# A change to a kernel

A Trainium2 kernel in raw Bass. Each change is traced through the code before it is run; then its result is given, and at the end why.

## The inputs

From the reference program:

~~~python
D_MODEL = 1024
BATCH = 1
SEQ = 256
DEPTH = 2
N_META = 16
CHUNK = 128
RET_HEADS = 8
RET_DK = D_MODEL // (2 * RET_HEADS)
RET_DV = 2 * RET_DK
SB_HEADS = 8
SB_DH = D_MODEL // (2 * SB_HEADS)
D_FF = ((8 * D_MODEL // 3 + 255) // 256) * 256
ROPE_BASE = 10000.0
EPS = 1e-6
COL_SIZES = [RET_HEADS * RET_DK, RET_HEADS * RET_DK, RET_HEADS * RET_DV, RET_HEADS * RET_DV,
             SB_HEADS * SB_DH, SB_HEADS * SB_DH, SB_HEADS * SB_DH, D_MODEL, D_MODEL]
D_IN = int(sum(COL_SIZES))
SPLITS = [int(s) for s in np.cumsum(COL_SIZES)[:-1]]
kernel_name = "hybrid_retention_stickbreaking_macaron"
_drawn_inputs = setup_inputs
def setup_inputs(seed: int = 0) -> dict:
    key = jax.random.key(seed)
    ks = jax.random.split(key, 20)
    f32 = jnp.float32
    def w(k, shape, fan_in):
        return jax.random.normal(k, shape, f32) * fan_in ** -0.5
    def gain(k, shape):
        return 1.0 + 0.01 * jax.random.normal(k, shape, f32)
    return {
        "x": jax.random.normal(ks[0], (BATCH, SEQ, D_MODEL), f32),
        "meta": jax.random.normal(ks[1], (N_META, D_MODEL), f32),
        "ffn1_norm": gain(ks[2], (DEPTH, D_MODEL)),
        "ffn1_w_gu": w(ks[3], (DEPTH, D_MODEL, 2 * D_FF), D_MODEL),
        "ffn1_w_down": w(ks[4], (DEPTH, D_FF, D_MODEL), D_FF),
        "mix_norm": gain(ks[5], (DEPTH, D_MODEL)),
        "w_in": w(ks[6], (DEPTH, D_MODEL, D_IN), D_MODEL),
        "ret_gn": gain(ks[7], (DEPTH, RET_HEADS * RET_DV)),
        "w_ret_proj": w(ks[8], (DEPTH, RET_HEADS * RET_DV, D_MODEL), RET_HEADS * RET_DV),
        "w_sb_proj": w(ks[9], (DEPTH, SB_HEADS * SB_DH, D_MODEL), SB_HEADS * SB_DH),
        "w_out": w(ks[10], (DEPTH, D_MODEL, D_MODEL), D_MODEL),
        "ffn2_norm": gain(ks[11], (DEPTH, D_MODEL)),
        "ffn2_w_gu": w(ks[12], (DEPTH, D_MODEL, 2 * D_FF), D_MODEL),
        "ffn2_w_down": w(ks[13], (DEPTH, D_FF, D_MODEL), D_FF),
        "final_norm": gain(ks[14], (D_MODEL,)),
    }
def setup_inputs(seed=0):
    import zlib
    import numpy as np
    out = dict(_drawn_inputs(seed))
    spreads = {}
    factors = {'ffn1_norm': 7.91, 'mix_norm': 5.114, 'ret_gn': 8.0, 'ffn2_norm': 8.0, 'final_norm': 5.756}
    for name, (base, spread) in spreads.items():
        noise = np.random.default_rng([zlib.crc32(name.encode()), seed]).standard_normal(out[name].shape)
        drawn = base * np.exp(spread * noise) if base else spread * noise
        out[name] = __import__('jax').numpy.asarray(drawn.astype(out[name].dtype))
    for name, factor in factors.items():
        out[name] = (out[name] * factor).astype(out[name].dtype)
    return out
~~~

## The kernel

This version passes the check below. Parts that the changes do not touch are left out, as marked.

~~~python
from contextlib import ExitStack
import concourse.bass as bass
import numpy as np
from concourse import mybir
F32 = mybir.dt.float32
F32R = mybir.dt.float32r
ALU = mybir.AluOpType
ACT = mybir.ActivationFunctionType
P = 128
D = 1024
DEPTH = 2
N_META = 16
SEQ = 256
T = N_META + SEQ
HEADS = 8
DK = 64
DV = 128
D_FF = 2816
EPS = 1e-6
DC = D // P
FC = D_FF // P
ITERS = FC // 2
BLOCKS = 8
PIECE = BLOCKS * P
RING = 4
TOK = [(0, P), (P, P), (2 * P, T - 2 * P)]
TAIL, TAIL0 = T - 2 * P, 2 * P
TILES = TOK[:2]
SEG = [0, T]
SCORES = T + (T - P)
GU = 4 * ITERS
QUADS = 2
FFN = GU + QUADS * ITERS
U_Q, U_K, U_V, U_G, U_SK, U_SV, U_GB, U_Y = 0, 2, 4, 8, 12, 14, 22, 26
U_SQ = [16, 17]
U_GA = [18, 19, 20, 21]
W_IN_UNITS = [*range(12), 14, 15, 16, 17, 12, 13, *range(18, 26)]
Y_UNITS = [("r", 0), ("r", 1), ("r", 2), ("s", 0), ("s", 1), ("s", 2), ("r", 3), ("s", 3)]
Y_STEPS = [(j, kind, pr, half) for j, (kind, pr) in enumerate(Y_UNITS) for half in range(2 if kind == "r" else 1)]
Y_BANKS = [0, 2, 4]
S_Y = 2 * U_Y
S_OUT = S_Y + len(Y_STEPS)
MIX = S_OUT + 8
OUT_BANKS = [6, 4, 0, 2]
OUT_AFTER = [None, 5, 6, 7]
PER_LAYER = 2 * FFN + MIX
UNITS = U_Y - U_V + len(Y_UNITS)
PAIRS = DC // 2
ADDS = PAIRS - 1
RET0, SB0 = 24, 37
RET_TAIL, SB_TAIL = 20, 36
K_HI, K_HI_TURNED = [(10, 12), (26, 28)], [(11, 13), (30, 32)]
K_LO, K_LO_TURNED = [(14, 16), (28, 30)], [(16, 18), (36, 38)]
Q_HI, Q_LO = [(14, 15), (34, 40)], [(18, 20), (36, 42)]
NEG = -2.0 ** 100
GAINS = (3 * DEPTH + 1) * DC
HALF = PIECE // 2
WARM = 3
KEPT_MASKS = 3
OUT_TOK = [N_META, N_META + P]
C_COS, C_SIN, C_DECAY = 0, T, 2 * T
C_TAIL = C_DECAY + HEADS * T
C_ONES, C_IDENT, C_NEG, C_CUM, C_ALL, C_NEG_TAIL, C_CUM_TAIL, C_LAST = (P * i for i in range(8))
SQUARES = 8 * P
def trunk(nc, stream, h_in, gn_gains, tables, squares, h_out):
    with ExitStack() as ctx:
        def sb(name, shape, dt=F32):
            return ctx.enter_context(nc.sbuf_tensor(name, shape, dt))
        def sem(name):
            return ctx.enter_context(nc.semaphore(name))
        raw = sb("raw", [P, RING, PIECE])
        w_hi = sb("w_hi", [P, RING, PIECE], F32R)
# ... lines 73 to 80 left out
        RET_C, SB_C, MERGE_C = 0, 8, 12
# ... lines 82 to 111 left out
        ssq = sb("ssq", [P, 2, T])
# ... lines 113 to 134 left out
        bank = ctx.enter_context(nc.psum_tensor("bank", [P, 8, 512], F32))
# ... lines 136 to 140 left out
        def strided_pair(c, step, n):
            return bank67[:, c:c + 2 * step].rearrange("p (i q) -> p i q", i=2)[:, :, 0:n]
        def twice(ap, q0):
            return ap[:, q0:T].unsqueeze(1).to_broadcast([P, 2, T - q0])
        def pair(n, q0):
            return bank[:, n:n + 2, q0:T]
        def first_query(l):
            return N_META if l == DEPTH - 1 else 0
        def pair_of(keys, c):
            return keys[:, c * T:(c + 2) * T].rearrange("p (c t) -> p c t", t=T)
        def all_pairs(x):
            return x[:, :].rearrange("p (c t) -> p c t", t=T)
        def stack_chunk(branch, hd):
            return RET_C + hd if branch == 0 else SB_C + hd if hd < 4 else MERGE_C + hd - 2
        def stacks(g, branch, unit, rows, parity):
            c0 = stack_chunk(branch, 4 * unit)
            return g[rows:rows + DK, c0:c0 + 4, 0:TAIL0].rearrange("p (c i) t -> p c i t", i=2)[:, :, parity, :]
        def keys_of(keys, unit, rows):
            return pair_of(keys, 2 * unit)[rows:rows + DK, :, 0:TAIL0]
        def tail_keys(keys):
            return keys[:, :].rearrange("p (c t) -> p c t", t=T)[:, :, TAIL0:T].unsqueeze(2).to_broadcast([P, 4, HEADS, TAIL])
        def first_kept(u, qf):
            return 0 if U_K <= u < U_G or U_SK <= u < U_SV + 2 else qf
        def hidden_banks(f, it):
            return 4 * ((f + it) % 2)
        def down_banks(f, q):
            return 4 * ((f + q + 1) % 2)
        def unit_banks(u):
            return 4 + 2 * u if u < 2 else 2 * (u % 2)
        def sum_bank(f):
            return 3 + hidden_banks(f, 1)
        MIX_SUM_BANK = 3
        def squares_home(rnd, p):
            return sqh[:, :, :] if rnd or p == 1 else xg[:, p - 2, :, :]
        def evicted(l, u):
            return l * UNITS + (u - U_V + 1)
        def layers(layer):
            for l in range(DEPTH):
                layer(l)
        raw_ready = [sem(f"raw_ready{i}") for i in range(RING)]
        hi_ready, lo_ready, piece_done = sem("hi_ready"), sem("lo_ready"), sem("piece_done")
        gn_gains_in, table_in, squares_in = sem("gn_gains_in"), sem("table_in"), sem("squares_in")
        raw_first, hi_first, lo_first, x_half = sem("raw_first"), sem("hi_first"), sem("lo_first"), sem("x_half")
        h_loaded = [sem(f"h_loaded{p}") for p in range(PAIRS)]
        pads_ready, masks_ready, out_stored = sem("pads_ready"), sem("masks_ready"), sem("out_stored")
        gained, last_half, last_sq, last_sum, sums_done = (sem("gained"), sem("last_half"), sem("last_sq"),
                                                           sem("last_sum"), sem("sums_done"))
        turned, tok_ms, tok_rms, tok_r, out_ready = (sem("turned"), sem("tok_ms"), sem("tok_rms"), sem("tok_r"),
                                                     sem("out_ready"))
        out_halves = sem("out_halves")
        h_new, xh_ready, x_ready = sem("h_new"), sem("xh_ready"), sem("x_ready")
        sq_ready, ssq_added, ssq_joined, ssum_done = sem("sq_ready"), sem("ssq_added"), sem("ssq_joined"), sem("ssum_done")
# ... lines 193 to 195 left out
        unit_evicted, swapped, rot_cos, rot_sin, rotated = sem("unit_evicted"), sem("swapped"), sem("rot_cos"), sem("rot_sin"), sem("rotated")
# ... lines 197 to 219 left out
        def _(sp_):
            def load(j, n):
                sp_.dma_start(raw[:, j, :], stream[n]).then_inc(raw_ready[j], 16)
            def load_h(p):
                c0, c1 = GAINS + 2 * p * T, GAINS + 2 * (p + 1) * T
                sp_.dma_start(gain_h[:, c0:c1], h_in[:, c0:c1]).then_inc(h_loaded[p], 16)
            sp_.dma_start(raw[:, 0, 0:HALF], stream[0, :, 0:HALF]).then_inc(raw_first, 16)
            sp_.dma_start(raw[:, 0, HALF:], stream[0, :, HALF:]).then_inc(raw_ready[0], 16)
            load(1, 1)
            load_h(2)
            load_h(3)
            load(2, 2)
            load(3, 3)
            sp_.dma_start(square[:, :], squares[:, 0:C_NEG]).then_inc(squares_in, 16)
            sp_.dma_start(staged, squares[:, C_NEG:SQUARES]).then_inc(squares_in, 16)
            for j in range(RING):
                sp_.wait_ge(lo_ready, j + 1)
                load(j, RING + j)
            sp_.dma_start(table[:, :], tables).then_inc(table_in, 16)
            sp_.dma_start(gn_gain[:, :, :], gn_gains).then_inc(gn_gains_in, 16)
            with sp_.Fori(2, DEPTH * PER_LAYER // RING) as i:
                for j in range(RING):
                    sp_.wait_ge(lo_ready, i * RING + (j - RING + 1))
                    load(j, i * RING + j)
            sp_.wait_ge(out_ready, 1)
            sp_.dma_start(h_out[0:P, 0:4 * P], out_tok[:, 0, 0:4 * P]).then_inc(out_stored, 16)
            sp_.wait_ge(out_ready, 2)
            sp_.dma_start(h_out[P:2 * P, 0:4 * P], out_tok[:, 1, 0:4 * P]).then_inc(out_stored, 16)
            sp_.wait_ge(out_stored, 16 * 4)
        @block.gpsimd
        def _(pool):
            pool.memset(eps[:, :], EPS).then_inc(pads_ready, 1)
            pool.memset(rqz_tail[:, :, :, :], 0.0).then_inc(pads_ready, 1)
            pool.memset(sqz_tail[:, :, :, :], 0.0).then_inc(pads_ready, 1)
            pool.memset(sv_cols[:, :, :, :], 0.0).then_inc(pads_ready, 1)
            def add_squares(rnd, p):
                pool.wait_ge(sq_ready, rnd * PAIRS + (p + 1))
                if p > 1:
                    pool.wait_ge(ssq_added, rnd * ADDS + (p - 1))
                pool.tensor_tensor(ssq[:, :, :], ssq[:, :, :], squares_home(rnd, p), ALU.add).then_inc(ssq_added, 1)
            def layer(l):
                for i in range(3):
                    if i == 2:
                        place_queries(l)
                    for p in range(1, PAIRS):
                        add_squares(l * 3 + i, p)
                    pool.wait_ge(ssq_added, (l * 3 + i) * ADDS + ADDS)
                    pool.tensor_tensor(ssq[:, 0, :], ssq[:, 0, :], ssq[:, 1, :], ALU.add).then_inc(ssq_joined, 1)
            def place_keys(keys):
                pool.tensor_copy(key_tail.rearrange("p (c h t) -> p c h t", c=4, h=HEADS), tail_keys(keys)).then_inc(key_tail_ready, 1)
            def place_tail_queries(dst, queries, placed):
                pool.wait_ge(pads_ready, 3)
                for i, f0 in enumerate((0, DK)):
                    mm = pool.tensor_copy(dst[f0:f0 + DK, :, i, :], all_pairs(queries)[f0:f0 + DK, :, TAIL0:T])
                mm.then_inc(placed, 1)
            def place_queries(l):
                pool.wait_ge(ssum_done, l * 3 + 2)
                pool.wait_ge(rotated, l * U_V + U_V)
                place_keys(rk)
                pool.wait_ge(key_tail_ready, 2 * l + 1)
                place_tail_queries(rqz_tail, sk, rq_tail_in)
                pool.wait_ge(rq_tail_in, l + 1)
                pool.wait_ge(ret_tail_scores, l + 1)
                pool.wait_ge(unit_evicted, evicted(l, U_SK + 1))
                place_keys(sk)
                pool.wait_ge(key_tail_ready, 2 * l + 2)
                pool.wait_ge(unit_evicted, evicted(l, U_SQ[1]))
                place_tail_queries(sqz_tail, rk, sq_tail_in)
                pool.wait_ge(sq_tail_in, l + 1)
            layers(layer)
            add_squares(3 * DEPTH, 1)
            n = 3 * DEPTH * ADDS
            for i, part in enumerate((ssq[:, 1, :], sqh[:, 0, :], sqh[:, 1, :])):
                pool.wait_ge(ssq_added, n + i + 1)
                if i == 1:
                    pool.wait_ge(sq_ready, 3 * DEPTH * PAIRS + PAIRS - 1)
                pool.tensor_tensor(ssq[:, 0, N_META:T], ssq[:, 0, N_META:T], part[:, N_META:T], ALU.add).then_inc(ssq_added, 1)
        @block.scalar
        def _(eng):
            def raw_count(n, slot):
                return (n - slot) * (16 // RING) + 16
            def split_hi(n, slot, first=False):
                if not first:
                    eng.wait_ge(piece_done, n - (RING - 1))
                eng.wait_ge(raw_ready[slot], raw_count(n, slot))
                eng.activation(w_hi[:, slot, :], raw[:, slot, :], ACT.Copy).then_inc(hi_ready, 1)
            def hi_of_h(rnd, p, q0):
                for c in (2 * p, 2 * p + 1):
                    eng.activation(xh[:, c, q0:T], h[:, c, q0:T], ACT.Copy, scale=gain[:, rnd, c:c + 1]).then_inc(xh_ready, 1)
            def squares_of_h(rnd, p, q0):
                c = 2 * p
                if p == 0:
                    eng.activation(ssq[:, :, q0:T], h[:, 0:2, q0:T], ACT.Square).then_inc(sq_ready, 1)
                else:
                    if p > 1 and rnd:
                        eng.wait_ge(ssq_added, rnd * ADDS + (p - 1))
                    eng.activation(squares_home(rnd, p)[:, :, q0:T], h[:, c:c + 2, q0:T], ACT.Square).then_inc(sq_ready, 1)
            def take_h(rnd, p, q0, final=False):
                eng.wait_ge(h_new, (rnd - 1) * PAIRS + (p + 1))
                if not final:
                    hi_of_h(rnd, p, q0)
                if not final or p < PAIRS - 1:
                    squares_of_h(rnd, p, q0)
                    return
                for c in (DC - 2, DC - 1):
                    eng.wait_ge(h_new, rnd * PAIRS + (c - DC + 2))
                    eng.activation(last_squares[:, c - DC + 2, q0:T], h[:, c, q0:T], ACT.Square).then_inc(last_sq, 1)
            def rms(rnd, q0):
                eng.wait_ge(ms_ready, rnd + 1)
                eng.activation(r[:, q0:T], ms[:, q0:T], ACT.Sqrt).then_inc(rms_ready, 1)
            def ffn(l, f):
                fi = l * 2 + f
                off = 0 if f == 0 else FFN + MIX
                base = l * PER_LAYER + off
                last = first_query(l) > 0 and f == 1
                q0 = first_query(l) if f else 0
                def silu(it):
                    eng.wait_ge(gate_scaled, fi * ITERS + it + 1)
                    eng.activation(act[:, :, q0:T], scl[:, :, q0:T], ACT.Silu).then_inc(gate_act, 1)
                def hidden_hi(it):
                    eng.wait_ge(g_val, fi * ITERS + it + 1)
                    eng.activation(gh[:, bass.ds(it * 2, 2), q0:T], gv[:, :, q0:T], ACT.Copy).then_inc(gh_ready, 1)
                for j in range(4):
                    if j == 3:
                        rms(l * 3 + 2 * f, q0)
                        eng.preload_act_table_set("silu_and_others")
                    split_hi(base + (j + RING), (off + j) % RING)
                silu(0)
                hidden_hi(0)
                with eng.Fori(1, ITERS) as it:
                    for j in range(4):
                        split_hi(base + it * 4 + (j + RING), (off + j) % RING)
                        if j == 1:
                            silu(it)
                    hidden_hi(it)
                eng.preload_act_table_set("sqrt_and_others")
                for q in range(QUADS):
                    for c in range(ITERS):
                        s = GU + q * ITERS + c
                        if c >= ITERS - 2:
                            take_h(l * 3 + 2 * f + 1, 2 * q + c - (ITERS - 2), q0, final=last)
                        if not last or s + RING < FFN:
                            split_hi(base + (s + RING), (off + s) % RING)
            def mixer(l):
                base = l * PER_LAYER + FFN
                qf = first_query(l)
                for s in range(MIX):
                    if s >= S_OUT and s % 2:
                        take_h(l * 3 + 2, (s - S_OUT) // 2, qf)
                    split_hi(base + (s + RING), (FFN + s) % RING)
                    u = s // 2
                    if s == 2:
                        rms(l * 3 + 1, 0)
                    if s == 2 * U_V:
                        eng.preload_act_table_set("silu_and_others")
                    if s % 2 and u < U_V:
                        q0 = first_kept(u, qf)
                        if u > 1:
                            eng.wait_ge(rotated, l * U_V + u - 1)
                        for q in range(4):
                            a, b = 32 * q, 32 * (q ^ 1)
                            eng.activation(crossed[u % 2][b:b + 32, :, q0:T], bank[a:a + 32, unit_banks(u):unit_banks(u) + 2, q0:T],
                                           ACT.Copy).then_inc(swapped, 1)
                    k = s // 2 - 1 - U_SV
                    if s % 2 == 0 and 0 <= k < 2:
                        eng.wait_ge(v_turned, l * 6 + (4 + k + 1))
                        eng.activation(sv[:, 0:2, 256 * k:256 * k + 256],
# ... lines 387 to 456 left out
                    if S_Y <= s < S_OUT and Y_STEPS[s - S_Y][1] == "s":
                        k = Y_STEPS[s - S_Y][2]
                        eng.wait_ge(y_merged, l * PAIRS + (k + 1))
                        c = MERGE_C + 2 * k
                        eng.activation(gh[:, c:c + 2, qf:T], ga[:, 2 * k:2 * k + 2, qf:T], ACT.Copy).then_inc(yh_ready, 1)
                    if s == S_OUT - 1:
                        eng.preload_act_table_set("sqrt_and_others")
                    for branch, keys, queries in ((0, rk, sk), (1, sk, rk)):
                        for unit in range(2):
                            if s == K_HI[branch][unit]:
                                if branch == 0:
                                    eng.wait_ge(rotated, l * U_V + U_K + unit + 1)
                                else:
                                    eng.wait_ge(unit_evicted, evicted(l, U_SK + unit))
                                for i, f0 in enumerate((0, DK)):
                                    eng.activation(stacks(gh, branch, unit, f0, i), keys_of(keys, unit, f0), ACT.Copy).then_inc(k_hi, 1)
# ... lines 473 to 481 left out
                            if s == Q_HI[branch][unit]:
                                if branch == 0:
                                    eng.wait_ge(rotated, l * U_V + unit + 1)
                                else:
                                    eng.wait_ge(unit_evicted, evicted(l, U_SQ[unit]))
                                    eng.wait_ge(ret_scores, l * HEADS + 4 * (unit + 1))
                                for i, f0 in enumerate((0, DK)):
                                    eng.activation(qs[f0:f0 + DK, 2 * unit:2 * unit + 2, i, qf:T],
                                                   pair_of(queries, 2 * unit)[f0:f0 + DK, :, qf:T], ACT.Copy).then_inc(q_hi, 1)
            def layer(l):
                ffn(l, 0)
                mixer(l)
                ffn(l, 1)
# ... lines 495 to 497 left out
            eng.preload_act_table_set("sqrt_and_others")
            eng.wait_ge(raw_first, 16)
            eng.activation(w_hi[:, 0, 0:HALF], raw[:, 0, 0:HALF], ACT.Copy).then_inc(hi_first, 1)
            eng.wait_ge(h_loaded[0], 16)
            hi_of_h(0, 0, 0)
            eng.wait_ge(raw_ready[0], 16)
            eng.activation(w_hi[:, 0, HALF:], raw[:, 0, HALF:], ACT.Copy).then_inc(hi_ready, 1)
            eng.wait_ge(h_loaded[1], 16)
            hi_of_h(0, 1, 0)
            split_hi(1, 1, first=True)
            eng.wait_ge(h_loaded[2], 16)
            hi_of_h(0, 2, 0)
            eng.wait_ge(h_loaded[3], 16)
            hi_of_h(0, 3, 0)
            split_hi(2, 2, first=True)
            squares_of_h(0, 0, 0)
            squares_of_h(0, 1, 0)
            split_hi(3, 3, first=True)
            squares_of_h(0, 2, 0)
            squares_of_h(0, 3, 0)
            eng.wait_ge(pads_ready, 1)
            layers(layer)
            eng.wait_ge(tok_ms, 1)
            eng.activation(r[:, 0:2], ms[:, 0:2], ACT.Sqrt).then_inc(tok_rms, 1)
            for i in range(2):
                eng.wait_ge(tok_r, 1)
                eng.wait_ge(turned, 3 + i)
                eng.activation(out_tok[:, i, 4 * P:], bank[:, 2 * i + 1, :], ACT.Copy, scale=ms[:, i:i + 1]).then_inc(out_halves, 1)
                eng.wait_ge(out_halves, i + 1)
                eng.dma_start(h_out[i * P:(i + 1) * P, 4 * P:], out_tok[:, i, 4 * P:]).then_inc(out_stored, 16)
        @block.vector
        def _(eng):
            def split_lo(n, slot):
                eng.wait_ge(hi_ready, n + 1)
                eng.tensor_tensor(w_lo[:, slot, :], raw[:, slot, :], w_hi[:, slot, :].bitcast(F32),
                                  ALU.subtract).then_inc(lo_ready, 1)
            def lo_of_chunk(rnd, c, q0, done):
                eng.wait_ge(xh_ready, rnd * DC + (c + 1))
                eng.scalar_tensor_tensor(xl[:, c, q0:T], h[:, c, q0:T], gain[:, rnd, c:c + 1], xh[:, c, q0:T].bitcast(F32),
                                         ALU.mult, ALU.subtract).then_inc(done, 1)
            def lo_of_h(rnd, p, q0):
                lo_of_chunk(rnd, 2 * p, q0, x_half)
                lo_of_chunk(rnd, 2 * p + 1, q0, x_ready)
            def norm_factor(rnd, q0, b):
                eng.wait_ge(ssum_done, rnd + 1)
                eng.tensor_scalar(ms[:, q0:T], bank[:, b, q0:T], 1.0 / DC, EPS, ALU.mult, ALU.add).then_inc(ms_ready, 1)
                eng.wait_ge(rms_ready, rnd + 1)
                eng.reciprocal(r[:, q0:T], r[:, q0:T]).then_inc(r_ready, 1)
            def update_h(rnd, p, b, factor, q0, final=False):
                c = 2 * p
                eng.scalar_tensor_tensor(h[:, c:c + 2, q0:T], pair(b, q0), factor, h[:, c:c + 2, q0:T],
                                         ALU.mult, ALU.add).then_inc(h_new, 1)
                if final:
                    eng.wait_ge(h_new, (rnd - 1) * PAIRS + (p + 1))
                    gain_of(rnd, c)
                    gain_of(rnd, c + 1)
                else:
                    lo_of_h(rnd, p, q0)
            def gain_of(rnd, c):
                eng.tensor_scalar(hg[:, c, :], h[:, c, N_META:T], gain[:, rnd, c:c + 1], None, ALU.mult).then_inc(gained, 1)
            def last_pair(rnd, n):
                for i, c in enumerate((DC - 2, DC - 1)):
                    if i == 0:
                        eng.wait_ge(last_half, 1)
                    else:
                        eng.wait_ge(piece_done, n + 1)
                    eng.scalar_tensor_tensor(h[:, c, N_META:T], bank[:, 6 + i, N_META:T], 0.5, h[:, c, N_META:T],
                                             ALU.mult, ALU.add).then_inc(h_new, 1)
                    eng.wait_ge(h_new, (rnd - 1) * PAIRS + (PAIRS + i))
                    gain_of(rnd, c)
            def ffn(l, f):
                fi = l * 2 + f
                off = 0 if f == 0 else FFN + MIX
                base = l * PER_LAYER + off
                last = first_query(l) > 0 and f == 1
                q0 = first_query(l) if f else 0
                def gate_out(it, b):
                    eng.wait_ge(piece_done, base + it * 4 + 2)
                    eng.tensor_tensor(scl[:, :, q0:T], pair(b, q0), twice(r, q0), ALU.mult).then_inc(gate_scaled, 1)
                def up_out(it, b):
                    eng.wait_ge(gate_act, fi * ITERS + it + 1)
                    eng.wait_ge(g_ready, fi * ITERS + it + 1)
                    eng.wait_ge(piece_done, base + it * 4 + 4)
                    eng.tensor_tensor(gv[:, :, q0:T], pair(b + 2, q0), act[:, :, q0:T], ALU.mult).then_inc(up_gated, 1)
                def next_lo(it, j):
                    split_lo(base + it * 4 + (j + RING), (off + j) % RING)
                def hidden(it):
                    i = fi * ITERS + it
                    eng.wait_ge(up_gated, i + 1)
                    eng.tensor_tensor(gv[:, :, q0:T], gv[:, :, q0:T], twice(r, q0), ALU.mult).then_inc(g_val, 1)
                    eng.wait_ge(gh_ready, i + 1)
                    eng.tensor_tensor(gl[:, bass.ds(it * 2, 2), q0:T], gv[:, :, q0:T],
                                      gh[:, bass.ds(it * 2, 2), q0:T].bitcast(F32), ALU.subtract).then_inc(g_ready, 1)
                for j in range(3):
                    next_lo(0, j)
                norm_factor(l * 3 + 2 * f, q0, sum_bank(f))
                eng.wait_ge(r_ready, l * 3 + 2 * f + 1)
                gate_out(0, hidden_banks(f, 0))
                next_lo(0, 3)
                up_out(0, hidden_banks(f, 0))
                hidden(0)
                with eng.Fori(0, ITERS // 2) as two:
                    for k in (1, 2):
                        it, b = two * 2 + k, hidden_banks(f, k)
                        next_lo(it, 0)
                        gate_out(it, b)
                        next_lo(it, 1)
                        next_lo(it, 2)
                        up_out(it, b)
                        next_lo(it, 3)
                        hidden(it)
                for q in range(QUADS):
                    for c in range(ITERS):
                        s = GU + q * ITERS + c
                        if c >= ITERS - 2:
                            k = c - (ITERS - 2)
                            if last and s == FFN - 1:
                                last_pair(3 * DEPTH, base + s)
                                break
                            eng.wait_ge(piece_done, base + (s + 1))
                            update_h(l * 3 + 2 * f + 1, 2 * q + k, down_banks(f, q) + 2 * k, 0.5, q0, final=last)
                        for n in [] if s == FFN - 2 else [s - 1, s] if s == FFN - 1 else [s]:
                            if not last or n + RING < FFN:
                                split_lo(base + (n + RING), (off + n) % RING)
            def mixer(l):
# ... lines 623 to 626 left out
                def times_cos(u):
                    q0 = first_kept(u, qf)
                    eng.wait_ge(swapped, l * 4 * U_V + 4 * (u + 1))
                    if u > 1:
                        eng.wait_ge(rotated, l * U_V + u - 1)
                    eng.tensor_tensor(upright[u % 2][:, :, q0:T], pair(unit_banks(u), q0), twice(r_cos, q0), ALU.mult).then_inc(rot_cos, 1)
                def rotate(k):
                    q0 = first_kept(k, qf)
                    tk, uk = crossed[k % 2], upright[k % 2]
                    eng.tensor_tensor(tk[:, :, q0:T], tk[:, :, q0:T], twice(r_sin, q0), ALU.mult).then_inc(rot_sin, 1)
                    eng.wait_ge(rot_sin, l * U_V + (k + 1))
                    eng.wait_ge(rot_cos, l * U_V + (k + 1))
                    dst = pair_of(sk if k < U_K else rk, 2 * (k % U_K))
                    eng.tensor_tensor(dst[:, :, q0:T], uk[:, :, q0:T], tk[:, :, q0:T], ALU.add).then_inc(rotated, 1)
                for s in range(MIX):
# ... lines 642 to 705 left out
                    def merged_lo(k):
                        c = MERGE_C + 2 * k
                        eng.wait_ge(yh_ready, l * PAIRS + (k + 1))
                        eng.tensor_tensor(gl[:, c:c + 2, qf:T], ga[:, 2 * k:2 * k + 2, qf:T],
                                          gh[:, c:c + 2, qf:T].bitcast(F32), ALU.subtract).then_inc(y_ready, 1)
# ... lines 711 to 775 left out
                    if (s - RET0) % 2 == 1 and 0 <= hd < HEADS:
# ... lines 777 to 779 left out
                        eng.tensor_tensor(bank[:, 5, TAIL0:T], bank[:, 5, TAIL0:T], ro_tail[:, TAIL * hd:TAIL * hd + TAIL],
                                          ALU.add).then_inc(ret_o_joined, 1)
                    hd = (s - SB0 - 3) // 2
                    if (s - SB0) % 2 == 1 and 0 <= hd < HEADS:
# ... lines 784 to 787 left out
                        eng.tensor_tensor(bank[f0:f0 + DK, 7, TAIL0:T], bank[f0:f0 + DK, 7, TAIL0:T],
                                          so_tail[f0:f0 + DK, TAIL * hd:TAIL * hd + TAIL], ALU.add).then_inc(sbo_joined, 1)
                    for branch, keys, queries in ((0, rk, sk), (1, sk, rk)):
                        for unit in range(2):
# ... lines 792 to 806 left out
                    if s % 2 == 0 and 0 <= k < 4:
                        turned = bank[:, 4, :].rearrange("p (i m f) -> p i m f", i=2, m=2)
                        eng.wait_ge(v_turned, l * 6 + (k + 1))
                        if k:
                            eng.wait_ge(v_ready, l * 6 + k)
                        eng.tensor_reduce(vsum[:, 0:2, :], turned, mybir.AxisListType.X, ALU.add).then_inc(v_summed, 1)
                        if k == 3:
                            eng.tensor_reduce(vsum[:, 2, 0:1], bank[:, 5, 3 * P:4 * P], mybir.AxisListType.X, ALU.add).then_inc(v_summed, 1)
                        eng.wait_ge(v_summed, l * 5 + (k + 1))
                        eng.scalar_tensor_tensor(rv[:, 0:2, 256 * k:256 * k + 256].rearrange("p i (m f) -> p i m f", m=2),
                                                 vsum[:, 0:2, :].unsqueeze(3).to_broadcast([P, 2, 2, P]), -1.0 / DV, turned,
                                                 ALU.mult, ALU.add).then_inc(v_ready, 1)
                        if k == 3:
                            eng.wait_ge(v_summed, l * 5 + 5)
                            eng.scalar_tensor_tensor(rv_tail[:, :], vsum[:, 2, 0:1].to_broadcast([P, P]), -1.0 / DV,
                                                     bank[:, 5, 3 * P:4 * P], ALU.mult, ALU.add).then_inc(rv_tail_ready, 1)
                    hd = (s - RET0) // 2
                    if (s - RET0) % 2 == 0 and 0 <= hd < HEADS:
# ... lines 825 to 834 left out
            def layer(l):
                ffn(l, 0)
                mixer(l)
                ffn(l, 1)
# ... lines 839 to 841 left out
                              ALU.subtract).then_inc(lo_first, 1)
            eng.wait_ge(h_loaded[0], 16)
            lo_of_chunk(0, 0, 0, x_half)
            lo_of_chunk(0, 1, 0, x_ready)
            eng.wait_ge(hi_ready, 1)
            eng.tensor_tensor(w_lo[:, 0, HALF:], raw[:, 0, HALF:], w_hi[:, 0, HALF:].bitcast(F32),
                              ALU.subtract).then_inc(lo_ready, 1)
            eng.wait_ge(h_loaded[1], 16)
            lo_of_h(0, 1, 0)
            split_lo(1, 1)
            eng.wait_ge(h_loaded[2], 16)
            lo_of_h(0, 2, 0)
            eng.wait_ge(h_loaded[3], 16)
            lo_of_h(0, 3, 0)
            split_lo(2, 2)
            split_lo(3, 3)
            eng.wait_ge(squares_in, 32)
            eng.tensor_copy(square_r[:, 0:C_NEG], square[:, :]).then_inc(masks_ready, 1)
            eng.tensor_copy(square_r[:, C_NEG:], staged).then_inc(masks_ready, 1)
            eng.memset(z_mask[:, :], 0.0).then_inc(masks_ready, 1)
            eng.wait_ge(masks_ready, 3)
            for c in (0, T):
                mm = eng.tensor_copy(z_mask[:, c:c + P], staged[:, 0:P])
            mm.then_inc(masks_ready, 1)
            layers(layer)
            eng.wait_ge(sums_done, 1)
            eng.tensor_scalar(ms[:, 0:2], bank[:, 4, 0:2], 1.0 / DC, EPS, ALU.mult, ALU.add).then_inc(tok_ms, 1)
            eng.wait_ge(tok_rms, 1)
            eng.reciprocal(ms[:, 0:2], r[:, 0:2]).then_inc(tok_r, 1)
# ... lines 871 to 875 left out
        def _(pe):
# ... lines 877 to 879 left out
            def in_passes(n, blocks, turns, waits):
                for part, bs, wait in waits:
                    wait()
                    for b in bs:
# ... lines 884 to 889 left out
                        else:
                            mm = pe.matmul(out, wh, lo, start=False, stop=last)
                mm.then_inc(piece_done, 1)
            def first_pieces(b):
                def x_hi(p):
                    pe.wait_ge(xh_ready, 2 * p + 2)
                def x_lo(p):
                    pe.wait_ge(x_ready, p + 1)
                def first_hi():
                    pe.wait_ge(hi_first, 1)
                    x_hi(0)
                def second_hi():
                    pe.wait_ge(hi_ready, 1)
                    x_hi(1)
                def third_hi():
                    pe.wait_ge(hi_ready, 2)
                    x_hi(2)
                low, high = range(4), range(4, BLOCKS)
# ... lines 908 to 910 left out
                in_passes(1, k_half(xh, xl, 1, b, 0), None,
                          [("hi hi", low, third_hi), ("hi hi", high, lambda: x_hi(3)),
                           ("lo hi", range(BLOCKS), lambda: pe.wait_ge(lo_ready, 2)),
                           ("hi lo", low, lambda: x_lo(2)), ("hi lo", high, lambda: x_lo(3))])
            def use(n, slot, blocks, before=None):
                pe.wait_ge(lo_ready, n + 1)
                for b, (hi, lo, out, first, last) in enumerate(blocks):
                    if before and b in before:
                        before[b]()
                    wh = w_hi[:, slot, b * P:(b + 1) * P]
                    wl = w_lo[:, slot, b * P:(b + 1) * P]
                    pe.matmul(out, wh, hi, start=first, stop=False)
                    pe.matmul(out, wh, lo, start=False, stop=False)
                    mm = pe.matmul(out, wl, hi, start=False, stop=last)
                mm.then_inc(piece_done, 1)
            def k_half(src_h, src_l, half, b, q0, halves=2, c0=0):
                return [(src_h[:, c0 + 4 * half + k, q0:T], src_l[:, c0 + 4 * half + k, q0:T], bank[:, b + m, q0:T],
                         half == 0 and k == 0, half == halves - 1 and k == 3) for k in range(4) for m in range(2)]
            def sum_of_squares(rnd, q0, b):
                pe.wait_ge(squares_in, 32)
                pe.wait_ge(ssq_joined, rnd + 1)
                pe.matmul(bank[:, b, q0:T], ones, ssq[:, 0, q0:T], start=True, stop=True).then_inc(ssum_done, 1)
            def first_unit(rnd, piece, early):
                def wait_half(p):
                    pe.wait_ge(x_half, rnd * PAIRS + (p + 1))
                def wait_x(p):
                    pe.wait_ge(x_ready, rnd * PAIRS + (p + 1))
                wait_half(0)
                piece(0, {0: lambda: wait_x(1) if early else None, 2: lambda: wait_x(0), 4: lambda: wait_half(1), 6: lambda: wait_x(1)})
                piece(1, {0: lambda: wait_half(2), 2: lambda: wait_x(2), 4: lambda: wait_half(3), 6: lambda: wait_x(3)})
            def ffn(l, f):
                fi = l * 2 + f
                off = 0 if f == 0 else FFN + MIX
                base = l * PER_LAYER + off
                rnd = l * 3 + 2 * f
                q0 = first_query(l) if f else 0
                def gate(it, half, b, before=None):
                    use(base + it * 4 + half, (off + half) % RING, k_half(xh, xl, half, b, q0), before)
                def up(it, half, b, before=None):
                    use(base + it * 4 + (2 + half), (off + 2 + half) % RING, k_half(xh, xl, half, b + 2, q0), before)
                def gate_and_up(it, b):
                    pe.wait_ge(gate_scaled, fi * ITERS + it - 1)
                    gate(it, 0, b)
                    gate(it, 1, b)
                    pe.wait_ge(up_gated, fi * ITERS + it - 1)
                    up(it, 0, b)
                    up(it, 1, b)
                b0, b1 = hidden_banks(f, 0), hidden_banks(f, 1)
                stats = {0: lambda: sum_of_squares(rnd, q0, sum_bank(f))}
                if rnd == 0:
                    first_pieces(b0)
                else:
                    first_unit(rnd, lambda half, before: gate(0, half, b0, before), f)
                up(0, 0, b0)
                up(0, 1, b0, stats if rnd else None)
                gate(1, 0, b1)
                gate(1, 1, b1, None if rnd else stats)
                pe.wait_ge(ms_ready, rnd + 1)
                up(1, 0, b1)
                up(1, 1, b1)
                with pe.Fori(1, ITERS // 2) as two:
                    gate_and_up(two * 2, b0)
                    gate_and_up(two * 2 + 1, b1)
                gate_and_up(ITERS - 1, b0)
                pe.wait_ge(up_gated, fi * ITERS + ITERS - 1)
                for q in range(QUADS):
                    if q:
                        pe.wait_ge(up_gated, fi * ITERS + ITERS)
                    for c in range(ITERS):
                        if q == 0 and c < ITERS - 1:
                            pe.wait_ge(g_ready, fi * ITERS + (c + 2 if c < ITERS - 2 else ITERS + 1))
                        if c < ITERS - 2:
                            blocks = [(2 * c + k, m, c == 0 and k == 0, False) for m in range(4) for k in range(2)]
                        else:
                            m0, k0 = 2 * (c - (ITERS - 2)), FC - 4
                            blocks = [(k0 + k, m0 + m, False, k == 3) for k in range(4) for m in range(2)]
                        s = GU + q * ITERS + c
                        if q0 and s == FFN - 1:
                            last_piece(base + s, (off + s) % RING, q0)
                            break
                        use(base + s, (off + s) % RING,
                            [(gh[:, k, q0:T], gl[:, k, q0:T], bank[:, down_banks(f, q) + m, q0:T], first, last)
                             for k, m, first, last in blocks])
# ... lines 994 to 1007 left out
            def turn_rows(i, half):
                pe.wait_ge(gained, 4 * half + 4)
                for c in range(4 * half, 4 * half + 4):
                    mm = pe.transpose(bank[:, 2 * i + half, P * (c % 4):P * (c % 4) + P], hg[:, c, P * i:P * i + P], ident)
                mm.then_inc(turned, 1)
            def turn_values(b, cols):
                for m in range(2):
                    for j, (t0, _) in enumerate(TILES):
                        mm = pe.transpose(bank[:, b, 256 * j + P * m:256 * j + P * m + P], scl[:, m, t0:t0 + P], ident)
                if cols is not None:
                    mm = pe.transpose(bank[:, b + 1, 3 * P:4 * P], cols, ident)
                mm.then_inc(v_turned, 1)
# ... lines 1020 to 1023 left out
                def piece(s, blocks, before=None):
                    use(base + s, (FFN + s) % RING, blocks, before)
                def subtract_sums(hd):
                    pe.wait_ge(sp_ready, l * HEADS + (hd + 1))
                    for part in (sp_hi, sp_lo):
                        pe.matmul(bank[:, 6, qf:SCORES], cum_r, part[:, qf:], start=False, stop=True, skip_group_check=True)
                        mm = pe.matmul(bank[:, 6, P:T], allneg_r, part[:, T:SCORES], start=False, stop=True, skip_group_check=True)
                    mm.then_inc(cum_done, 1)
                def scores(b, branch, hd):
                    chunk = stack_chunk(branch, hd)
                    for i, (t0, _) in enumerate(TILES):
                        q = max(t0, qf)
                        c = SEG[i] + q - t0
                        for g in (gh, gl):
                            mm = pe.matmul(bank[:, b, c:c + T - q], g[:, chunk, t0:t0 + P], qs[:, hd // 2, hd % 2, q:T],
                                           start=((branch == 0 or hd < KEPT_MASKS) and i == 0 and g is gh), stop=True, skip_group_check=True)
                    return mm
                def tail_scores(b, queries):
                    for c in range(4):
                        mm = pe.matmul(bank[:, b, 2 * TAIL * c:2 * TAIL * (c + 1)].rearrange("p (i q) -> p i q", i=2),
                                       key_tail[:, P * c:P * (c + 1)], queries[:, c, :, :], start=(c == 0), stop=True, skip_group_check=True)
                    return mm
# ... lines 1046 to 1177 left out
            def layer(l):
                ffn(l, 0)
                mixer(l)
                ffn(l, 1)
# ... lines 1182 to 1195 left out
    def k_halves(w, c0, cols, halves=2):
        for half in range(halves):
            part = w[half * 4 * P:(half + 1) * 4 * P, c0:c0 + cols]
            pieces.append(part.reshape(4, P, cols).transpose(1, 0, 2).reshape(P, PIECE))
    def ffn(gu, down):
        for it in range(ITERS):
            k_halves(gu, it * 2 * P, 2 * P)
            k_halves(gu, D_FF + it * 2 * P, 2 * P)
        for q in range(QUADS):
            for c in range(ITERS - 2):
                part = down[c * 2 * P:(c + 1) * 2 * P, q * 4 * P:(q + 1) * 4 * P]
                pieces.append(part.reshape(2, P, 4, P).transpose(1, 2, 0, 3).reshape(P, PIECE))
            for half in range(2):
                part = down[(FC - 4) * P:, (q * 4 + half * 2) * P:(q * 4 + half * 2 + 2) * P]
                pieces.append(part.reshape(4, P, 2 * P).transpose(1, 0, 2).reshape(P, PIECE))
# ... lines 1211 to 1243 left out
def kernel(**inputs):
# ... lines 1245 to 1258 left out
    args = [nc.dram_tensor(name, v.shape, mybir.dt.from_np(v.dtype), kind="ExternalInput").ap()
            for name, v in arrays.items()]
    out = nc.dram_tensor("out", (SEQ, D), F32, kind="ExternalOutput").ap()
# ... lines 1262 to 1265 left out
~~~

## The check

Each version is built for the chip and then run in the instruction-level simulator with its race detector on. The run must end, and the outputs must be finite and agree with the reference within bounds. A version can fail by a data race, a semaphore race, a deadlock, NaN or inf, wrong values, a read of memory that it has not written, or a refusal by the build. The simulator fills memory that was never written with NaN and refuses most reads of bytes that still belong to an earlier tile.

## Change 1, to the kernel above

~~~diff
--- before.py
+++ after.py
@@ -178,6 +178,7 @@
             for l in range(DEPTH):
                 layer(l)
         raw_ready = [sem(f"raw_ready{i}") for i in range(RING)]
+        hi_in = [sem(f"hi_in{i}") for i in range(RING)]
         hi_ready, lo_ready, piece_done = sem("hi_ready"), sem("lo_ready"), sem("piece_done")
         gn_gains_in, table_in, squares_in = sem("gn_gains_in"), sem("table_in"), sem("squares_in")
         raw_first, hi_first, lo_first, x_half = sem("raw_first"), sem("hi_first"), sem("lo_first"), sem("x_half")
@@ -257,14 +258,47 @@
                 if p > 1:
                     pool.wait_ge(ssq_added, rnd * ADDS + (p - 1))
                 pool.tensor_tensor(ssq[:, :, :], ssq[:, :, :], squares_home(rnd, p), ALU.add).then_inc(ssq_added, 1)
+            def cast_hi(n, slot):
+                pool.wait_ge(piece_done, n - (RING - 1))
+                pool.dma_start(w_hi[:, slot, :], stream[n]).then_inc(hi_in[slot], 16)
+            def squares_after(rnd, p):
+                if p:
+                    add_squares(rnd, p)
+                if p == PAIRS - 1:
+                    join_squares(rnd)
+            def join_squares(rnd):
+                pool.wait_ge(ssq_added, rnd * ADDS + ADDS)
+                pool.tensor_tensor(ssq[:, 0, :], ssq[:, 0, :], ssq[:, 1, :], ALU.add).then_inc(ssq_joined, 1)
+            def ffn(l, f):
+                off = 0 if f == 0 else FFN + MIX
+                base = l * PER_LAYER + off
+                last = first_query(l) > 0 and f == 1
+                with pool.Fori(0, ITERS) as it:
+                    for j in range(4):
+                        cast_hi(base + it * 4 + (j + RING), (off + j) % RING)
+                for q in range(QUADS):
+                    for c in range(ITERS):
+                        s = GU + q * ITERS + c
+                        if not last or s + RING < FFN:
+                            cast_hi(base + (s + RING), (off + s) % RING)
+                        if c >= ITERS - 2 and not last:
+                            squares_after(l * 3 + 2 * f + 1, 2 * q + c - (ITERS - 2))
+            def mixer(l):
+                base = l * PER_LAYER + FFN
+                for s in range(MIX):
+                    cast_hi(base + (s + RING), (FFN + s) % RING)
+                    if s == 2 * U_V + 1:
+                        place_first_keys(l)
+                    if s == 2 * U_SK + 4:
+                        place_second_keys(l)
+                    if s == 2 * U_SQ[1] + 1:
+                        place_last_queries(l)
+                    if s >= S_OUT and s % 2:
+                        squares_after(l * 3 + 2, (s - S_OUT) // 2)
             def layer(l):
-                for i in range(3):
-                    if i == 2:
-                        place_queries(l)
-                    for p in range(1, PAIRS):
-                        add_squares(l * 3 + i, p)
-                    pool.wait_ge(ssq_added, (l * 3 + i) * ADDS + ADDS)
-                    pool.tensor_tensor(ssq[:, 0, :], ssq[:, 0, :], ssq[:, 1, :], ALU.add).then_inc(ssq_joined, 1)
+                ffn(l, 0)
+                mixer(l)
+                ffn(l, 1)
             def place_keys(keys):
                 pool.tensor_copy(key_tail.rearrange("p (c h t) -> p c h t", c=4, h=HEADS), tail_keys(keys)).then_inc(key_tail_ready, 1)
             def place_tail_queries(dst, queries, placed):
@@ -272,20 +306,25 @@
                 for i, f0 in enumerate((0, DK)):
                     mm = pool.tensor_copy(dst[f0:f0 + DK, :, i, :], all_pairs(queries)[f0:f0 + DK, :, TAIL0:T])
                 mm.then_inc(placed, 1)
-            def place_queries(l):
+            def place_first_keys(l):
                 pool.wait_ge(ssum_done, l * 3 + 2)
                 pool.wait_ge(rotated, l * U_V + U_V)
                 place_keys(rk)
                 pool.wait_ge(key_tail_ready, 2 * l + 1)
                 place_tail_queries(rqz_tail, sk, rq_tail_in)
                 pool.wait_ge(rq_tail_in, l + 1)
+            def place_second_keys(l):
                 pool.wait_ge(ret_tail_scores, l + 1)
                 pool.wait_ge(unit_evicted, evicted(l, U_SK + 1))
                 place_keys(sk)
                 pool.wait_ge(key_tail_ready, 2 * l + 2)
+            def place_last_queries(l):
                 pool.wait_ge(unit_evicted, evicted(l, U_SQ[1]))
                 place_tail_queries(sqz_tail, rk, sq_tail_in)
                 pool.wait_ge(sq_tail_in, l + 1)
+            for p in range(1, PAIRS):
+                add_squares(0, p)
+            join_squares(0)
             layers(layer)
             add_squares(3 * DEPTH, 1)
             n = 3 * DEPTH * ADDS
@@ -298,9 +337,7 @@
         def _(eng):
             def raw_count(n, slot):
                 return (n - slot) * (16 // RING) + 16
-            def split_hi(n, slot, first=False):
-                if not first:
-                    eng.wait_ge(piece_done, n - (RING - 1))
+            def split_hi(n, slot):
                 eng.wait_ge(raw_ready[slot], raw_count(n, slot))
                 eng.activation(w_hi[:, slot, :], raw[:, slot, :], ACT.Copy).then_inc(hi_ready, 1)
             def hi_of_h(rnd, p, q0):
@@ -343,14 +380,10 @@
                     if j == 3:
                         rms(l * 3 + 2 * f, q0)
                         eng.preload_act_table_set("silu_and_others")
-                    split_hi(base + (j + RING), (off + j) % RING)
                 silu(0)
                 hidden_hi(0)
                 with eng.Fori(1, ITERS) as it:
-                    for j in range(4):
-                        split_hi(base + it * 4 + (j + RING), (off + j) % RING)
-                        if j == 1:
-                            silu(it)
+                    silu(it)
                     hidden_hi(it)
                 eng.preload_act_table_set("sqrt_and_others")
                 for q in range(QUADS):
@@ -358,15 +391,12 @@
                         s = GU + q * ITERS + c
                         if c >= ITERS - 2:
                             take_h(l * 3 + 2 * f + 1, 2 * q + c - (ITERS - 2), q0, final=last)
-                        if not last or s + RING < FFN:
-                            split_hi(base + (s + RING), (off + s) % RING)
             def mixer(l):
                 base = l * PER_LAYER + FFN
                 qf = first_query(l)
                 for s in range(MIX):
                     if s >= S_OUT and s % 2:
                         take_h(l * 3 + 2, (s - S_OUT) // 2, qf)
-                    split_hi(base + (s + RING), (FFN + s) % RING)
                     u = s // 2
                     if s == 2:
                         rms(l * 3 + 1, 0)
@@ -504,15 +534,15 @@
             eng.activation(w_hi[:, 0, HALF:], raw[:, 0, HALF:], ACT.Copy).then_inc(hi_ready, 1)
             eng.wait_ge(h_loaded[1], 16)
             hi_of_h(0, 1, 0)
-            split_hi(1, 1, first=True)
+            split_hi(1, 1)
             eng.wait_ge(h_loaded[2], 16)
             hi_of_h(0, 2, 0)
             eng.wait_ge(h_loaded[3], 16)
             hi_of_h(0, 3, 0)
-            split_hi(2, 2, first=True)
+            split_hi(2, 2)
             squares_of_h(0, 0, 0)
             squares_of_h(0, 1, 0)
-            split_hi(3, 3, first=True)
+            split_hi(3, 3)
             squares_of_h(0, 2, 0)
             squares_of_h(0, 3, 0)
             eng.wait_ge(pads_ready, 1)
@@ -527,8 +557,12 @@
                 eng.dma_start(h_out[i * P:(i + 1) * P, 4 * P:], out_tok[:, i, 4 * P:]).then_inc(out_stored, 16)
         @block.vector
         def _(eng):
-            def split_lo(n, slot):
-                eng.wait_ge(hi_ready, n + 1)
+            def split_lo(n, slot, first=False):
+                if first:
+                    eng.wait_ge(hi_ready, n + 1)
+                else:
+                    eng.wait_ge(hi_in[slot], (n - slot) * (16 // RING))
+                    eng.wait_ge(raw_ready[slot], (n - slot) * (16 // RING) + 16)
                 eng.tensor_tensor(w_lo[:, slot, :], raw[:, slot, :], w_hi[:, slot, :].bitcast(F32),
                                   ALU.subtract).then_inc(lo_ready, 1)
             def lo_of_chunk(rnd, c, q0, done):
@@ -848,13 +882,13 @@
                               ALU.subtract).then_inc(lo_ready, 1)
             eng.wait_ge(h_loaded[1], 16)
             lo_of_h(0, 1, 0)
-            split_lo(1, 1)
+            split_lo(1, 1, first=True)
             eng.wait_ge(h_loaded[2], 16)
             lo_of_h(0, 2, 0)
             eng.wait_ge(h_loaded[3], 16)
             lo_of_h(0, 3, 0)
-            split_lo(2, 2)
-            split_lo(3, 3)
+            split_lo(2, 2, first=True)
+            split_lo(3, 3, first=True)
             eng.wait_ge(squares_in, 32)
             eng.tensor_copy(square_r[:, 0:C_NEG], square[:, :]).then_inc(masks_ready, 1)
             eng.tensor_copy(square_r[:, C_NEG:], staged).then_inc(masks_ready, 1)
~~~

### Trace

1. The hunks in order.
- New semaphores `hi_in[0..3]`.
- GpSimd gains `cast_hi` (a DMA from `stream[n]` into `w_hi[:, slot, :]`), `squares_after`, `join_squares`, `ffn` and `mixer`. `place_queries` is split in three.
- GpSimd does round 0's squares before `layers(layer)`.
- ScalarE's `split_hi` loses its `piece_done` wait. Its calls in `ffn` and `mixer` are removed; those for pieces 1, 2 and 3 stay.
- VectorE's `split_lo` waits `hi_in[slot]` and `raw_ready[slot]`, or `hi_ready` when `first=True`.
- VectorE's prologue passes `first=True` for pieces 1 to 3.

2. Is the cast DMA legal? `w_hi` is F32R. The Trainium skill says a float32r destination always casts, and that a cast during DMA needs the GpSimd queue. The queue is `pool`, source and destination are both [128, 1024], and the 128 partitions spray over all engines. `stream[n]` with a loop value follows the form that `load` uses. Legal.

3. Semaphore counts. The first cast on slot 0 is n=4: `hi_in[0]` reaches 16, and the wait is (4-0)*4 = 16. For n=8 the wait is 32, after two casts. `raw_ready[0]` for n=4 is 4*4+16 = 32: the prologue's 16 plus the reload's 16. Can two casts into one slot be in flight and mix their counts? `cast_hi(8, 0)` waits `piece_done` ≥ 5, so piece 4 is done. Piece 4 waited `lo_ready` ≥ 5, which came after `hi_in[0]` ≥ 16. The earlier cast has landed, so the counts are clean.

4. Overwrites of the ring. `cast_hi(n)` waits `piece_done` ≥ n-3, so piece n-4, the slot's last reader, is done. `split_lo(n)` writes `w_lo[slot]` after `hi_in`, and so inherits that wait. PE's `use` waits `lo_ready` ≥ n+1, which lies behind both. The reload of `raw` waits `lo_ready`; ScalarE no longer reads `raw` past piece 3, and for those four pieces the VectorE subtraction follows `hi_ready`. The ring is ordered throughout.

5. Does GpSimd's program order deadlock? Before the loops it waits `sq_ready` 2, 3, 4, fed by ScalarE's prologue, which depends only on loads. In `ffn`, step s casts after `piece_done` ≥ base+s+1. At s=31 or 32 of the GU+11q+c tail the same piece releases `update_h`, then `take_h`, then `sq_ready`. ScalarE's p=2 waits for GpSimd's p=1 add, one quad earlier. Round numbers 3l+1, 3l+2 and 3l+3 each get three adds and one join; the last FFN skips them and the code after the layers handles it. No cycle shows here.

6. The key placement. `place_first_keys` runs at s=9, after the cast of mixer piece 13, and waits for four rotations, whose units are pieces 0 to 7. The second runs at s=28, after `RET_TAIL` = 20. The third runs at s=35, with unit 17 being pieces 34 and 35 and `SB_TAIL` = 36. The lines in the PE mixer that consume these are left out, but the printed positions are consistent.

7. The removed ScalarE blocks and the waits that went with them. `split_hi(base + (s + RING), ...)` used to wait `piece_done` ≥ n-3 = base+s+1, which says that mixer piece s has finished. Which ScalarE instructions lean on that? In `ffn`, `silu` waits `gate_scaled`, `hidden_hi` waits `g_val`, `take_h` waits `h_new` and `rms` waits `ms_ready`. Each is fed by VectorE after its own `piece_done` wait, `ssum_done` or, for the first half of the last pair, `last_half`. Those stand by themselves.

8. The mixer differs. The code is `if s % 2 and u < U_V:`, then `if u > 1: eng.wait_ge(rotated, ...)`, then `eng.activation(crossed[u % 2][b:b + 32, :, q0:T], bank[a:a + 32, unit_banks(u):unit_banks(u) + 2, q0:T], ...)`. What holds this read until PE has written the banks? For u=0, s=1, `unit_banks(0)` is 4, so it reads banks 4 and 5, the output of mixer pieces 0 and 1. The wait formerly in front was `piece_done` ≥ base+2 from `split_hi(base+5, ...)`, and it is gone.

9. Substitutes for that wait, at l=0. ScalarE's previous instructions are `take_h(1, 3, ...)`, whose `h_new` ≥ 4 only proves that the last down piece, base-1, is done. Step s=0 has no mixer wait: `s >= S_OUT` is false, `rms` is at s=2, `k` is negative, and the left-out ScalarE lines follow this read within a step. Even a hidden wait at s=0 could not stand for piece 1 unless it were added for it, and no hunk adds one. Moreover, PE cannot finish pieces 0 and 1 before `xh_ready` of pair 3, which ScalarE's own `hi_of_h(1, 3)` has just fed. ScalarE therefore reaches the read as PE is only getting to the second half.

10. The other units. At u=1, s=3, `rms` waits `ms_ready` ≥ 2, behind the sum of squares, which does not order piece 3. At u=2, `rotated` ≥ 1 orders unit 0's rotation, not pieces 4 and 5 into banks 0 and 1. VectorE's `times_cos` waits `swapped`, so it printed no `piece_done` either; its bank read loses its order as well, apart from whatever left-out VectorE lines supply.

11. What the failure looks like. PE writes banks 4 and 5 while ScalarE reads them in the same quadrants, with no semaphore between. The skill says that such accesses collide in PSUM. The banks already hold the down projection's quad 0 (`down_banks(0, 0)` = 4), so the read is of written, finite bytes. Wrong q and k would follow, but the unordered pair is met first and is there on every schedule, since no chain orders it.

12. Weighing: the DMA cast, counts, ring and GpSimd order hold. The lost `piece_done` wait before the `crossed` copies does not. The forecast is a data race on the PSUM banks between PE's mixer pieces and ScalarE's copy, ahead of any value comparison.

Verdict before the run: it fails with a data race (chance of passing: 4 in 100).

### Result

The version failed with a data race.

~~~text
PsumBankConflict: PSUM bank conflict (core 0): Activation READ(bank) and the earlier PE WRITE(bank) both use PSUM bank 4, partitions 0-31, and nothing orders them: the earlier instruction is PE instruction #1621 and engine Activation is only synchronized with PE instructions through #1588.
Prior Instruction I-5198 :  PE Matmult out=[dt.float32@bank_set+2048:[[4096, 128], [1, 272]]] in=[dt.float32r@xh_set+1360:[[2176, 128], [1, 272]], dt.float32r@w_lo_set+3328:[[4096, 128], [1, 128]]] start_tensor_calc=False stop_tensor_calc=False tile_size=(128, 128) tile_position=(0, 0) 
Current Instruction I-953 : ACT Activation out=[dt.float32@act_set+17408:[[544, 32], [1, 544]]] in=[dt.float32@bank_set+2048:[[4096, 32], [512, 2], [1, 272]], 0, 1, 0] func=ActivationFunctionType.Copy  update:S[swapped]++1
~~~

## Why change 1 failed

Another version passed the same check. Against the failing version:

~~~diff
--- before.py
+++ after.py
@@ -404,6 +404,7 @@
                         eng.preload_act_table_set("silu_and_others")
                     if s % 2 and u < U_V:
                         q0 = first_kept(u, qf)
+                        eng.wait_ge(piece_done, base + (s + 1))
                         if u > 1:
                             eng.wait_ge(rotated, l * U_V + u - 1)
                         for q in range(4):
~~~

At l=0, ScalarE reaches `s == 1` and runs `eng.activation(crossed[u % 2][b:b + 32, :, q0:T], bank[a:a + 32, unit_banks(u):unit_banks(u) + 2, q0:T], ...)` on banks 4 and 5. The change deleted `split_hi(base + (s + RING), ...)` before it, and with it the wait `piece_done` ≥ base+2. ScalarE's last proof of PE progress is then `h_new` ≥ 4, behind the last down piece.

The operands fit. bank+2048 is bank 4 (4*512). w_lo+3328 is slot 3, block 2, and (FFN+1) % 4 = 67 % 4 = 3, so it is mixer piece 1. xh+1360 is chunk 5. With eight blocks of three matmuls, 1588+24+9 = 1621, so #1588 is likely the last matmul of the down projection.

The rule comes from the message: two engines on one PSUM bank and quadrant need an order.

The repair's `eng.wait_ge(piece_done, base + (s + 1))` restores that order. It is a cure, since the last matmul of each piece carries the increment. A chip would be harmed too (not run there): nothing holds the read until the sums are complete, and the Trainium skill says that an overlap raises PSUM_COLLISION, with colliding reads mostly returning wrong data.

The trace in hindsight. Step 8 decided it, by asking what held the `crossed` copy, and step 9 excluded the substitutes; the operands confirm bank 4 and mixer piece 1.

Step 5 is false in "at s=31 or 32 of the GU+11q+c tail": with GU = 44 and c = 9 or 10, s is 53 and 54, then 64 and 65. Its argument does not depend on those values.

Step 9's picture of PE's pair-3 waits rests on left-out mixer lines. Step 6 also rests on left-out PE lines.

The repaired version's pass settles, for the simulator, the doubts on the cast, counts, ring and GpSimd order. Step 10's second loss, the `times_cos` bank read, was none in either version: a left-out VectorE line waits `piece_done` ≥ base+(s+1) in every mixer step.

To carry over. When a block is moved off an engine, list the semaphore waits inside it and check, for each later PSUM read on that engine, whether one of those waits was its only order behind the PE.
